# A change to a kernel

A Trainium2 kernel in raw Bass. Each change is traced through the code before it is run; then its result is given, and at the end why.

## The inputs

From the reference program:

~~~python
D_MODEL = 1024
BATCH = 1
SEQ = 1024
DEPTH = 2
GRID_W = 64
Q_BLOCK = 128
HEAD_DIM = 64
N_HEADS_A = 8
N_KV_A = 2
N_HEADS_B = 4
MLA_Q_RANK = 192
MLA_KV_RANK = 128
MLA_NOPE = 64
MLA_ROPE = 32
MLA_V = 64
N_HEADS_C = 4
DIFF_QK = 32
DIFF_V = 64
D_FF = 2816
CONV_W = 3
ROPE_BASE = 10000.0
EPS = 1e-6
A_WIDTH = N_HEADS_A * HEAD_DIM + 2 * N_KV_A * HEAD_DIM
B_WIDTH = MLA_Q_RANK + MLA_KV_RANK + MLA_ROPE
C_WIDTH = 2 * N_HEADS_C * 2 * DIFF_QK + N_HEADS_C * DIFF_V
IN_WIDTH = A_WIDTH + B_WIDTH + C_WIDTH
MIX_WIDTH = N_HEADS_A * HEAD_DIM + N_HEADS_B * MLA_V + N_HEADS_C * DIFF_V
kernel_name = 'hybrid_parallel_heads_encoder'
_drawn_inputs = setup_inputs
def setup_inputs(seed: int = 0) -> dict:
    key = jax.random.key(seed)
    ks = jax.random.split(key, 21)
    def nrm(k, shape, scale):
        return scale * jax.random.normal(k, shape, jnp.float32)
    def gain(k, shape):
        return 1.0 + 0.02 * jax.random.normal(k, shape, jnp.float32)
    L = DEPTH
    return dict(
        x=jax.random.normal(ks[0], (BATCH, SEQ, D_MODEL), jnp.float32),
        norm_attn=gain(ks[1], (L, D_MODEL)),
        w_in=nrm(ks[2], (L, D_MODEL, IN_WIDTH), D_MODEL ** -0.5),
        q_norm_a=gain(ks[3], (L, HEAD_DIM)),
        k_norm_a=gain(ks[4], (L, HEAD_DIM)),
        q_a_norm_b=gain(ks[5], (L, MLA_Q_RANK)),
        w_uq_b=nrm(ks[6], (L, MLA_Q_RANK, N_HEADS_B * (MLA_NOPE + MLA_ROPE)), MLA_Q_RANK ** -0.5),
        kv_a_norm_b=gain(ks[7], (L, MLA_KV_RANK)),
        w_ukv_b=nrm(ks[8], (L, MLA_KV_RANK, N_HEADS_B * (MLA_NOPE + MLA_V)), MLA_KV_RANK ** -0.5),
        lambda_q1_c=nrm(ks[9], (L, DIFF_QK), 0.1),
        lambda_k1_c=nrm(ks[10], (L, DIFF_QK), 0.1),
        lambda_q2_c=nrm(ks[11], (L, DIFF_QK), 0.1),
        lambda_k2_c=nrm(ks[12], (L, DIFF_QK), 0.1),
        subln_c=gain(ks[13], (L, DIFF_V)),
        w_out=nrm(ks[14], (L, MIX_WIDTH, D_MODEL), MIX_WIDTH ** -0.5),
        norm_ffn=gain(ks[15], (L, D_MODEL)),
        w_up=nrm(ks[16], (L, D_MODEL, 2 * D_FF), D_MODEL ** -0.5),
        conv_w=nrm(ks[17], (L, CONV_W, 2 * D_FF), CONV_W ** -0.5),
        conv_b=nrm(ks[18], (L, 2 * D_FF), 0.01),
        w_down=nrm(ks[19], (L, D_FF, D_MODEL), D_FF ** -0.5),
        final_norm=gain(ks[20], (D_MODEL,)),
    )
def setup_inputs(seed=0):
    import zlib
    import numpy as np
    out = dict(_drawn_inputs(seed))
    spreads = {}
    factors = {'norm_attn': 2.745,
     'q_norm_a': 8.0,
     'k_norm_a': 8.0,
     'q_a_norm_b': 8.0,
     'kv_a_norm_b': 8.0,
     'lambda_q1_c': 4.842,
     'lambda_k1_c': 8.0,
     'subln_c': 5.061,
     'norm_ffn': 2.681,
     'conv_b': 5.476,
     'final_norm': 2.952}
    for name, (base, spread) in spreads.items():
        noise = np.random.default_rng([zlib.crc32(name.encode()), seed]).standard_normal(out[name].shape)
        drawn = base * np.exp(spread * noise) if base else spread * noise
        out[name] = __import__('jax').numpy.asarray(drawn.astype(out[name].dtype))
    for name, factor in factors.items():
        out[name] = (out[name] * factor).astype(out[name].dtype)
    return out
~~~

## The kernel

This version passes the check below. Parts that the changes do not touch are left out, as marked.

~~~python
from contextlib import ExitStack
import numpy as np
import concourse.bass as bass
from concourse import mybir
F32 = mybir.dt.float32
F32R = mybir.dt.float32r
F16 = mybir.dt.float16
ALU = mybir.AluOpType
ACT = mybir.ActivationFunctionType
AX = mybir.AxisListType
P = 128
L, T, D = 2, 1024, 1024
KT = D // P
TT = T // P
# ... lines 15 to 20 left out
FT = FF // P
# ... lines 22 to 33 left out
ITEMS = [0, 1, 2, "uq", "ukv"] + list(range(3, NT))
NI = len(ITEMS)
# ... lines 36 to 55 left out
V_CONV = V_LAM + 4 * CQK
V_LI = V_CONV + 4 * 2 * FT
VW = V_LI + 2
C_ID, C_ONE, C_BLK, C_SC, C_EPS = 0, P, 2 * P, 3 * P, 3 * P + 4
# ... lines 60 to 90 left out
def build(nc, x_in, first_gain, w_in, w_uq, w_ukv, w_out, w_up, w_down, vecs, consts, dist, rope_a, rope_b, out):
# ... lines 92 to 100 left out
    with ctx:
# ... lines 102 to 107 left out
        xsum, xroot = (sb(ctx, n, [P, TT]) for n in ("xsum", "xroot"))
# ... lines 109 to 113 left out
        xinv, xinv_r = twin(ctx, "xinv", [P, TT])
        yroot, yinv = sb(ctx, "yroot", [P, TT]), sb(ctx, "yinv", [P, TT])
# ... lines 116 to 119 left out
        eps = cst[:, C_EPS:C_EPS + 1]
# ... lines 121 to 124 left out
        sq, r = sb(ph1, "sq", [P, T]), sb(ph1, "r", [P, T])
# ... lines 126 to 133 left out
        draw = sb(ph3, "draw", [P, 2, D])
        dnh, dnl = sb(ph3, "dnh", [P, 2, D], F32R), sb(ph3, "dnl", [P, 2, D], F32R)
# ... lines 136 to 149 left out
        vst1 = sb(ph2, "vst1", [P, TT, P], F32R)
        dtab = sb(ph2, "dtab", [P, DW + P], F16)
        ptf, ptf_r = twin(ph2, "ptf", [P, NPT, HALF])
        vfull0 = sb(ph2, "vfull0", [P, TT, P])
        prob1b = sb(ph2, "prob1b", [P, 2, T])
        vfull = [vfull0, sb(ph2, "vfull1", [P, TT, P])]
        prob, prob_r = twin(ph2, "prob", [P, 2, 4, T])
        vst = [sb(ph2, "vst0", [P, TT, P], F32R), vst1]
        nmx = sb(ph2, "nmx", [P, 2, 8])
        dinv, dinv_r = twin(ph2, "dinv", [P, 4])
        croot, cinv = sb(ph2, "croot", [P, 4 * TT]), sb(ph2, "cinv", [P, 4 * TT])
        rsum, rinv = sb(ph2, "rsum", [P, 2, 8]), sb(ph2, "rinv", [P, 2, 8])
        ph2.close()
        ps = ctx.enter_context(nc.psum_tensor("ps", [P, 8, HALF], F32))
        def sem(name):
            return ctx.enter_context(nc.semaphore(name))
        fence = sem("fence")
# ... lines 167 to 170 left out
        xt_done, xt_copied, x_root, x_inverted = sem("xt_done"), sem("xt_copied"), sem("x_root"), sem("x_inverted")
        x_in_full = [sem(f"x_in_full{m}") for m in range(TT)]
        x_final, x_squared, sq_added, xg_hi, xg_lo = (sem(n) for n in ("x_final", "x_squared", "sq_added", "xg_hi", "xg_lo"))
        aside_hi, aside_lo = sem("aside_hi"), sem("aside_lo")
        wraw_full = [sem("wraw_full0"), sem("wraw_full1")]
        w_hi, w_lo, proj_done, z_ready = sem("w_hi"), sem("w_lo"), sem("proj_done"), sem("z_ready")
# ... lines 177 to 200 left out
        def meet(eng, l, n):
            settle(eng)
            eng.drain().then_inc(fence, 1)
            eng.wait_ge(fence, l * 5 + 5 * n + 5)
# ... lines 205 to 220 left out
        RAWS = [raw_dmas(NI - 2 + (NI + p) % 2) for p in range(2)]
# ... lines 222 to 228 left out
        def ring(kind, a, s):
            slot = SLOT_OF[event_no(kind, a)]
            return rg[:, 2 * slot + s, :] if slot < 2 else xr[:, 2 * (slot - 2) + s, :]
        def out_no(t):
            return OUTS.index(t) + 1
        def job_no(kind, a):
            return JOB_LIST.index((kind, a))
        FREED = [x for x in JOB_LIST if x not in SPLITS or x == ("uq", 0)]
        def free_no(kind, a):
            return FREED.index((kind, a)) + 1
        READY = [x for x in JOB_LIST if x[0] not in ("scq", "sckv", "sa")]
        NR = len(READY)
        def ready_no(kind, a):
            return READY.index((kind, a))
        def item_no(t):
            return ITEMS.index(t)
        stage, stage_r = ([a[:, i, :] for a in four for i in range(2)] for four in ((z, e, ra, rb_), (z_r, e_r, ra_r, rb_r)))
        def down_part(l, g, j):
            last = l == L - 1 and isinstance(g, int) and g == GROUPS - 1
            return (j % KT, j // KT) if last else (j // 2, j % 2)
        def half(a, j):
            t, b = j % KT, j // KT
            return a[:, t, b * HALF:(b + 1) * HALF]
        def half_square(j):
            if j % KT == 0:
                return rstd[:, j // KT * HALF:(j // KT + 1) * HALF]
            return cv[:, j % 4 // 2, j % 2 * HALF:(j % 2 + 1) * HALF]
        def half_of(a, n):
            return a[:, n * HALF:(n + 1) * HALF]
        GAINED, GAINED_R = ([half_of(a, n) for a in (z_[:, 0, :], z_[:, 1, :], e_[:, 0, :], e_[:, 1, :], w[:, 0:T], w[:, T:2 * T]) for n in range(2)]
                            for z_, e_, w in ((z, e, wraw), (z_r, e_r, wraw_r)))
        SCALED = [half_of(a, n) for a in (u[:, 0, 0:T], u[:, 1, 0:T], sq3[:, :], sq[:, :], r[:, :]) for n in range(2)]
        def fin_bank(j):
            return ps[:, {8: 4, 9: 5, 10: 6, 11: 7, 15: 4}.get(j, 1 + j % 3), :]
# ... lines 263 to 269 stand in the diff
        LOADED0, VALUES0 = {}, {}
        for hh in range(0, NB + NC + NA, 2):
            g = HEADS[hh][0]
            LOADED0.setdefault(g, LOADED[0])
            VALUES0.setdefault(g, VALUES[0])
            for p in range(2):
                LOADED[p] += LOADS[g]
                VALUES[p] += 1 if g == "C" else 2
        def wslot(w, i):
            return w[:, i * KT * P:(i + 1) * KT * P]
        def up_weights(par):
            return ((w1h, w1l), (w0h, w0l))[par]
        def down_weights(g):
            if isinstance(g, int) and g == GROUPS - 1:
                return tuple(w[:, :].rearrange("p (f n) -> p f n", f=2) for w in up_weights(FT % 2))
            return dnh[:, :, :], dnl[:, :, :]
        def head(hh):
            return HEADS[hh]
        def unit(k, j=0):
            group = head(k // 2)[0]
            hh, u = j * 2 + k // 2, j * 4 + k
            tile = j + k // 4 - HEAD0[group] // 2
            return dict(group=group, par=k // 2 % 2, half=k % 2, u=u, hh=hh, h=hh - HEAD0[group], pair=tile, tile=tile + MIX0[group],
                        ab=u - (U_A - U_C) if group == "A" else u, items=8 if group == "C" else 4, k=k, item0=j * 16 + items_before(k))
        LOOP_0 = U_A
        LOOP_K = 4
        LOOPS = 3
        def ahead(y):
            return (2 if y["group"] == "C" else 1) if y["k"] >= 2 else 0
        def own_items(y):
            return y["items"] - ahead(y) if y else 0
        crep, crep_r = ([a[:, 2 * c:2 * c + 2, :].rearrange("p m n -> p (m n)") for c in range(2)] for a in (ptf, ptf_r))
        def second_map(q):
            return (prob1a, prob1b)[q // 2][:, q % 2, :]
# ... lines 304 to 337 left out
        def _(sp):
            sp.dma_start(cst[:, :], consts).then_inc(const_loaded, 16)
            sp.dma_start(gain0[:, :], first_gain).then_inc(const_loaded, 16)
            for m in range(TT):
                sp.dma_start(stage[m], x_in[m * P:(m + 1) * P, :]).then_inc(x_in_full[m], 16)
            def raw_load(l, n, wait=True):
                row = l
                if wait:
                    sp.wait_ge(w_lo, l * NI + n - 1)
# ... lines 347 to 352 left out
                elif it == "ukv":
# ... lines 354 to 359 left out
            for l in range(L):
# ... lines 361 to 365 left out
                def store_event(kind, a):
                    n = event_no(kind, a)
                    stored = ring_stored[SLOT_OF[n]]
                    if (kind, a) in WHOLE:
                        sp.wait_ge(job_free, l * len(FREED) + free_no(kind, a))
                        i = [t for t in range(NT) if TILES[t][0] == "vc"].index(a)
                        sp.dma_start(vc_d.rearrange("(m p) c -> p m c", p=P)[:, :, i * P:(i + 1) * P],
                                     ring(kind, a, 0).bitcast(F32).rearrange("p (m c) -> p m c", m=TT)).then_inc(stored, 16)
                        return
                    for s, ready in enumerate((split_hi, split_lo)):
                        sp.wait_ge(ready, l * len(SPLITS) + split_no(kind, a))
                        src = ring(kind, a, s).bitcast(F32)
                        if kind in ("tr", "tv"):
                            c0 = 0 if kind == "tv" else (1 + a) * P
                            sp.dma_start(v_d[s].rearrange("(m p) c -> p m c", p=P)[:, :, c0:c0 + P],
                                         src.rearrange("p (m c) -> p m c", m=TT)).then_inc(stored, 16)
                        elif kind == "uq":
                            dst = qr_d[s] if a == 0 else qn_d[s, (a - 1) * P:a * P, :]
                            sp.dma_start(dst, src).then_inc(stored, 16)
                        elif kind == "ukv":
                            sp.dma_start(kn_d[s, a * P:(a + 1) * P, :], src).then_inc(stored, 16)
                        elif kind == "kr":
# ... lines 388 to 393 left out
                def load_operands(hh):
# ... lines 395 to 404 left out
                    elif group == "B":
# ... lines 406 to 430 left out
                for t in range(NT):
                    while n < NI and n <= item_no(t) + (3 if t >= 4 else AHEAD.get(t, 2)):
# ... lines 433 to 458 left out
                sp.wait_ge(w_lo, (l + 1) * NI)
# ... lines 460 to 510 left out
        def _(pool):
            def add_squares(n0, s0, sq_bufs):
                for t in range(1, KT):
                    pool.wait_ge(x_squared, n0 + t + 1)
# ... lines 515 to 517 left out
            def lo_item(l, n):
                it, w = ITEMS[n], wslot(wraw, n % 2)
                pool.wait_ge(w_hi, l * NI + n + 1)
                if it == "uq":
                    pool.tensor_tensor(wql[:, 0, :], w[:, 0:384], wqh[:, 0, :].bitcast(F32), ALU.subtract)
                    pool.tensor_tensor(wql[:, 1, :], w[:, 384:768], wqh[:, 1, :].bitcast(F32), ALU.subtract).then_inc(w_lo, 1)
                elif it == "ukv":
                    pool.tensor_tensor(wkl[:, :], w[:, 0:512], wkh[:, :].bitcast(F32), ALU.subtract).then_inc(w_lo, 1)
                else:
                    pool.tensor_tensor(wslot(w0l, it % 2), w, wslot(w0h, it % 2).bitcast(F32), ALU.subtract).then_inc(w_lo, 1)
# ... lines 528 to 531 left out
            for l in range(L):
                for n in range(2, NI):
# ... lines 534 to 590 left out
                def add_square(t):
                    pool.wait_ge(x_squared, l * 16 + 8 + t + 1)
# ... lines 593 to 605 left out
                    for n in range(2):
                        lo_item(l + 1, n)
                    add_squares(l * 16 + 16, l * 14 + 14, [cv[:, 0, :], cv[:, 1, :]])
                    meet(pool, l, 1)
            n = 0
            for j in range(2 * KT):
                if j % KT in (0, KT - 1):
                    continue
                pool.wait_ge(half_squared, j + 1)
                if n:
                    pool.wait_ge(half_added, n)
                pool.tensor_tensor(half_square(j // KT * KT), half_square(j // KT * KT), half_square(j), ALU.add).then_inc(half_added, 1)
                n += 1
        @block.scalar
        def _(act):
            def gained(t, gain, final):
                act.wait_ge(*final)
                act.activation(xgh[:, t, :], xT[:, t, :], ACT.Identity, scale=gain[:, t:t + 1]).then_inc(xg_hi, 1)
            def square(t, final, s0, *bufs):
                act.wait_ge(*final)
                if t > len(bufs):
                    act.wait_ge(sq_added, s0 + t - len(bufs))
                act.activation(rstd[:, :] if t == 0 else bufs[t % len(bufs)], xT[:, t, :], ACT.Square).then_inc(x_squared, 1)
            def hi_item(l, n, wait=True):
                it, w = ITEMS[n], wslot(wraw, n % 2)
                act.wait_ge(wraw_full[n % 2], (l * RAWS[n % 2] + raw_dmas(n)) * 16)
                if it == "uq":
                    act.activation(wqh[:, 0, :], w[:, 0:384], ACT.Copy)
                    act.activation(wqh[:, 1, :], w[:, 384:768], ACT.Copy).then_inc(w_hi, 1)
                elif it == "ukv":
                    act.activation(wkh[:, :], w[:, 0:512], ACT.Copy).then_inc(w_hi, 1)
                else:
                    if wait:
                        act.wait_ge(proj_done, l * NT + it - 1)
# ... lines 640 to 660 stand in the diff
                    act.activation(two(dst), ps[:, 4 + 2 * (j % 2):6 + 2 * (j % 2), :], ACT.Sqrt, bias=bias, scale=scale).then_inc(job_free, 1)
                def ring_free(kind, a):
                    n = event_no(kind, a)
                    before = [m for m in range(n) if SLOT_OF[m] == SLOT_OF[n]]
                    if before:
                        act.wait_ge(ring_stored[SLOT_OF[n]], (l * RINGS[SLOT_OF[n]] + ring_dmas(before[-1])) * 16)
                    elif SLOT_OF[n] >= 2:
                        act.wait_ge(x_stored, l * 16 + 16)
                def hi_event(kind, a):
                    rows = slice(0, P)
                    if kind == "uq":
                        act.wait_ge(roped, l + 1)
                        src = e[:, 0, :]
                    elif kind == "kr":
                        act.wait_ge(out_ready, l * len(OUTS) + out_no(a))
                        src, rows = e[:, 1, :], slice(KR0, KR1)
                    else:
                        src = z[:, a % 2, :]
                        if a in OUTS:
                            act.wait_ge(out_ready, l * len(OUTS) + out_no(a))
                        else:
                            act.wait_ge(z_ready, l * NT + a + 1)
                    ring_free(kind, a)
                    act.activation(ring(kind, a, 0)[rows, :], src[rows, :], ACT.Copy).then_inc(split_hi, 1)
                def job(kind, a):
                    j = job_no(kind, a)
                    if kind in ("scq", "sckv", "sa"):
                        act.wait_ge(sq_free, l * len(SQUARED) + {"scq": 2, "sckv": 3}.get(kind) if kind != "sa" else l * len(SQUARED) + SQUARED.index(a) + 1)
                    else:
                        act.wait_ge(job_ready, l * NR + ready_no(kind, a) + 1)
                    src = ps[:, 4 + 2 * (j % 2):6 + 2 * (j % 2), :]
                    if kind == "sx" and l == 0:
                        act.activation(two(rstd[:, :]), src, ACT.Copy).then_inc(job_free, 1)
                    elif kind in ("sx", "scq", "sckv", "sa"):
                        if kind == "scq":
                            act.wait_ge(r_free, l + 1)
                        elif kind == "sckv":
                            act.wait_ge(latent_ready, l * 2 + 1)
                        elif kind == "sa" and a == A_TILES[0]:
                            act.wait_ge(latent_ready, l * 2 + 2)
                        elif kind == "sa":
# ... lines 702 to 705 left out
                        root(j, r[:, :], {"sx": 1.0 / D, "scq": 1.0 / QR, "sckv": 1.0 / KVR, "sa": 1.0 / HD}[kind])
                    elif kind == "uq" and a == 0:
                        act.activation(two(e[:, 0, :]), src, ACT.Copy, scale=SCALE_B).then_inc(job_free, 1)
                    elif kind == "uq":
                        ring_free(kind, a)
                        act.activation(two(ring(kind, a, 0)), src, ACT.Copy, scale=SCALE_B).then_inc(split_hi, 1)
                    elif kind == "ukv" and a < 2:
                        ring_free(kind, a)
                        act.activation(two(ring(kind, a, 0)), src, ACT.Copy).then_inc(split_hi, 1)
                    elif kind == "ukv":
                        act.wait_ge(split_lo, l * len(SPLITS) + (split_no("uq", 0) if a == 3 else split_no("kr", 1)))
                        act.activation(two(e[:, 3 - a, :]), src, ACT.Copy).then_inc(job_free, 1)
                    else:
                        ring_free(kind, a)
                        s4 = src.rearrange("p b (m c) -> p (b m) c", m=4)
                        dst = ring(kind, a, 0).rearrange("p (m c) -> p m c", m=TT)
# ... lines 722 to 725 left out
                def exp_item(x, i):
                    it, b = x["item0"] + i, x["half"]
                    act.wait_ge(max_done, l * NS + it + 1)
                    if x["group"] == "C":
# ... lines 730 to 738 left out
                        scale = -1.0
                    else:
                        dst, scale = prob[:, b, i, :], 1.0
                    act.activation(two(dst), score_banks(i), ACT.Exp, bias=nmx[:, b, i:i + 1],
                                   scale=scale, accum_out=rsum[:, b, i:i + 1]).then_inc(exp_done, 1)
                nxt = 2
                for t in range(NT):
                    while nxt < NI and nxt <= item_no(t) + AHEAD.get(t, 2):
# ... lines 747 to 764 left out
                    if t in SQUARED:
# ... lines 766 to 769 left out
                        act.activation(sq[0:rows, :], (ckv if t == 2 else z[:, t % 2, :])[0:rows, :], ACT.Square).then_inc(sq_ready, 1)
# ... lines 771 to 789 left out
                def act_unit(x, prev, nx, after):
                    for s in range(8):
# ... lines 792 to 808 left out
                        if x["k"] == NU - 1 and s < 2:
                            act.wait_ge(c_summed, l * 2 + s + 1)
                            act.activation(prob1b[:, s, :], prob1a[:, s, :], ACT.Square).then_inc(c_squared, 1)
                        if x["k"] == NU - 1 and s == 5:
                            act.wait_ge(c_stat, l * 2 + 2)
                            act.activation(croot[:, :], ps[:, 2, 0:4 * TT], ACT.Sqrt, bias=eps, scale=1.0 / HD).then_inc(c_root, 1)
                        if x["k"] == NU - 1 and s >= 6:
                            c = s - 6
                            act.wait_ge(c_inverted, l + 1)
                            act.activation(crep[c].rearrange("p (m n) -> p m n", n=HD), cinv[:, 2 * TT * c:2 * TT * (c + 1)].unsqueeze(2).to_broadcast([P, 2 * TT, HD]),
# ... lines 819 to 834 left out
                def hi_up(f, par):
# ... lines 836 to 838 left out
                    elif f == 1:
                        act.wait_ge(op_done, l * KT + KT)
                    act.activation(up_weights(par)[0][:, :], wraw[:, :], ACT.Copy).then_inc(up_hi, 1)
                def hi_down(g):
# ... lines 843 to 845 left out
                    elif not (isinstance(g, int) and g == 0):
# ... lines 847 to 849 left out
                for t in range(2, KT):
                    hi_out(t)
                    square(t - 2, (x_final, l * KT + KT + t - 2 + 1), l * 14 + 7, sq3[:, :])
                    if t - 2 < ASIDE:
                        act.activation(ah[:, QUAD - ASIDE + t - 2, :], xT[:, t - 2, :], ACT.Identity, scale=vec[:, V_FFN + t - 2:V_FFN + t - 1]).then_inc(aside_hi, 1)
                hi_up(0, 0)
                square(6, (x_final, l * KT + KT + 6 + 1), l * 14 + 7, sq3[:, :])
                act.wait_ge(op_done, l * KT + KT)
                for t in GAIN_ORDER:
                    gained(t, vec[:, V_FFN:V_FFN + KT], (x_final, l * KT + KT + t + 1))
                square(7, (x_final, l * KT + KT + 7 + 1), l * 14 + 7, sq3[:, :])
                hi_up(1, 1)
                act.wait_ge(stat_done, l + 1)
                act.activation(two(sq3[:, :]), ps[:, 6:8, :], ACT.Sqrt, bias=eps, scale=1.0 / D).then_inc(root_done, 1)
                hi_down(0)
                def mid_tap(f, c):
# ... lines 866 to 868 left out
                    act.activation(cv[:, c, :], u[:, c, 1:T + 1], ACT.Identity,
                                   scale=vec[:, bass.ds(f + (V_CONV + 2 * FT + c * FT), 1)],
                                   bias=vec[:, bass.ds(f + (V_CONV + 6 * FT + c * FT), 1)]).then_inc(tap_mid, 1)
# ... lines 872 to 879 left out
                def act_step(m, q):
# ... lines 881 to 886 left out
                    elif not (isinstance(f, int) and f == FT - 2):
# ... lines 888 to 897 left out
                        final = (y_done, (l + 1) * (16 * GROUPS) - 16 + 2 * t + 2)
                        gained(t, vec[:, V_NEXT:V_NEXT + KT], final)
                        square(t, final, l * 14 + 14, cv[:, 0, :], cv[:, 1, :])
                    meet(act, l, 1)
            def root_half(b):
                act.wait_ge(stat_done, L + b + 1)
                act.activation(yroot[:, 4 * b:4 * b + 4], ps[:, 0, 4 * b:4 * b + 4], ACT.Sqrt, bias=eps, scale=1.0 / D).then_inc(root_done, 1)
            for j in range(2 * KT):
                t = j % KT
                act.wait_ge(y_done, L * (16 * GROUPS) - 16 + j + 1)
                if j >= 4 and (j - 4) % KT == KT - 1:
                    act.wait_ge(stat_done, L + (j - 4) // KT + 1)
                elif j >= 4 and (j - 4) % KT:
                    act.wait_ge(half_added, (KT - 2) * ((j - 4) // KT) + (j - 4) % KT)
                act.activation(half_square(j), half(xT, j), ACT.Square).then_inc(half_squared, 1)
                if j >= len(GAINED):
                    act.wait_ge(fin_trans, j - len(GAINED) + 1)
                act.activation(GAINED[j % len(GAINED)], half(xT, j), ACT.Identity, scale=vec[:, V_NEXT + t:V_NEXT + t + 1]).then_inc(fin_ready, 1)
                if j == KT + 2:
                    root_half(0)
            root_half(1)
        @block.vector
        def _(dve):
            step = Steps(dve, dve_step)
            for s, n in ((pt_lo, PT_CREDIT), (exp_done, EXP_CREDIT), (av_done, AV_CREDIT), (o_read, O_CREDIT), (o_ready, O_CREDIT), (norm_copied, N_CREDIT), (mix_lo, MIX_CREDIT)):
                for c in range(n):
                    dve.memset(small[64:65, 6:7], 0.0).then_inc(s, 1)
                    dve.wait_ge(s, c + 1)
            def lo_gained(t, n, gain):
                dve.wait_ge(xg_hi, n)
                dve.scalar_tensor_tensor(xgl[:, t, :], xT[:, t, :], gain[:, t:t + 1], xgh[:, t, :].bitcast(F32),
                                         ALU.mult, ALU.subtract).then_inc(xg_lo, 1)
            dve.wait_ge(const_loaded, 32)
            def first_copy(t):
# ... lines 932 to 941 stand in the diff
            for t in range(KT):
# ... lines 943 to 950 stand in the diff
                def evacuate(t):
                    dve.wait_ge(proj_done, l * NT + t + 1)
                    zz = ckv if t == 2 else z[:, t % 2, :]
                    if t == 2:
                        dve.wait_ge(x_stored, l * 16 + 16)
                    if ("z", t - 2) in SPLITS:
                        dve.wait_ge(split_lo, l * len(SPLITS) + split_no("z", t - 2))
                    if t == 14:
                        dve.wait_ge(job_ready, l * NR + ready_no("tv", 12) + 1)
                    if t == 1:
                        dve.tensor_tensor(two(z[0:CQ1, 1, :]), ps[0:CQ1, 2:4, :], two(rstd[0:CQ1, :]), ALU.mult)
                        dve.tensor_tensor(two(e[KR0:KR1, 1, :]), ps[KR0:KR1, 2:4, :], two(rstd[KR0:KR1, :]), ALU.mult).then_inc(z_ready, 1)
                        dve.wait_ge(z_ready, l * NT + t + 1)
                        return
                    for b in range(2):
                        src, dst, rs = ps[:, 2 * (t % 2) + b, :], zz[:, b * HALF:(b + 1) * HALF], rstd[:, b * HALF:(b + 1) * HALF]
                        if TILES[t][0] == "cq_":
                            i = C_TILES.index(t) // 2
                            ins = dve.scalar_tensor_tensor(dst, src, cst[:, C_SC + i:C_SC + i + 1], rs, ALU.mult, ALU.mult)
                        else:
                            ins = dve.tensor_tensor(dst, src, rs, ALU.mult)
                    ins.then_inc(z_ready, 1)
                    dve.wait_ge(z_ready, l * NT + t + 1)
                def rope(v, tab, r0, r1, shift, other):
                    mask = [j // (2 * shift) * 2 * shift + (j + shift) % (2 * shift) for j in range(32)]
                    settle(dve)
                    step(dve.stream_shuffle(other[r0:r1, :], v[r0:r1, :], mask))
                    step(dve.tensor_tensor(other[r0:r1, :], other[r0:r1, :], tab[r0:r1, 1, :], ALU.mult))
                    step(dve.tensor_tensor(v[r0:r1, :], v[r0:r1, :], tab[r0:r1, 0, :], ALU.mult))
                    return dve.tensor_tensor(v[r0:r1, :], v[r0:r1, :], other[r0:r1, :], ALU.add)
                def latent(t, slot, gain, rows):
                    zz = ckv if t == 2 else z[0:rows, t, :]
                    step(dve.scalar_tensor_tensor(zz, zz, gain, r[0:rows, :], ALU.mult, ALU.mult))
                    step(dve.tensor_copy(ch[0:rows, slot, :], zz))
# ... lines 985 to 988 left out
                def lo_event(kind, a):
# ... lines 990 to 997 left out
                    elif kind == "ukv":
                        ins = dve.tensor_tensor(two(lo), src, two(hi.bitcast(F32)), ALU.subtract)
                    elif kind in ("tr", "tv"):
                        ins = dve.tensor_tensor(lo.rearrange("p (m c) -> p m c", m=TT), src.rearrange("p b (m c) -> p (b m) c", m=4),
                                                hi.bitcast(F32).rearrange("p (m c) -> p m c", m=TT), ALU.subtract)
# ... lines 1003 to 1007 left out
                def per_head(t):
# ... lines 1009 to 1011 left out
                    step(dve.reciprocal(r[:, :], r[:, :]))
# ... lines 1013 to 1031 left out
                else:
                    dve.reciprocal(rstd[:, :], r[:, :]).then_inc(r_free, 1)
# ... lines 1034 to 1044 left out
                step(dve.reciprocal(r[:, :], r[:, :]))
# ... lines 1046 to 1050 left out
                step(dve.reciprocal(r[:, :], r[:, :]))
# ... lines 1052 to 1078 left out
                def mix_maps(x, i):
# ... lines 1080 to 1082 left out
                    step(dve.reciprocal(rinv[:, b, c], rsum[:, b, c]))
# ... lines 1084 to 1090 left out
                def reciprocal_sums(x):
# ... lines 1092 to 1096 left out
                    dve.reciprocal(dinv[:, 0:4], sums).then_inc(dinv_done, 1)
# ... lines 1098 to 1107 left out
                def dve_unit(x, prev, nx, after):
                    for s in range(8):
# ... lines 1110 to 1125 left out
                        if x["k"] == NU - 1 and s == 5:
                            dve.wait_ge(c_root, l + 1)
                            dve.reciprocal(cinv[:, :], croot[:, :]).then_inc(c_inverted, 1)
# ... lines 1129 to 1145 left out
                for t in range(KT):
                    dve.wait_ge(op_done, l * KT + t + 1)
                    dve.wait_ge(x_back[t], l * 16 + 16)
                    dve.tensor_tensor(two(xT[:, t, :]), ps[:, 2 * (t % 2):2 * (t % 2) + 2, :], two(xT[:, t, :]), ALU.add).then_inc(x_final, 1)
# ... lines 1150 to 1156 left out
                dve.reciprocal(rstd[:, :], sq3[:, :]).then_inc(rstd_done, 1)
# ... lines 1158 to 1230 left out
                def scale_half(j):
                    b = j // KT
                    dve.wait_ge(fin_trans, j + 1)
                    if j >= len(SCALED):
                        dve.wait_ge(out_stored[j % len(SCALED)], 16 * (j // len(SCALED)))
                    dve.tensor_tensor(SCALED[j % len(SCALED)].rearrange("p (m d) -> p m d", m=4), fin_bank(j).rearrange("p (m d) -> p m d", m=4),
                                      yinv[:, 4 * b:4 * b + 4].unsqueeze(2).to_broadcast([P, 4, P]), ALU.mult).then_inc(fin_copied, 1)
                def invert_half(b):
                    dve.wait_ge(root_done, L + b + 1)
                    dve.reciprocal(yinv[:, 4 * b:4 * b + 4], yroot[:, 4 * b:4 * b + 4]).then_inc(rstd_done, 1)
                    dve.wait_ge(rstd_done, L + b + 1)
                for j in range(16):
                    add_down(GROUPS - 1, j)
                    if l < L - 1 and j % 2:
                        dve.wait_ge(y_done, l * (16 * GROUPS) + 16 * (GROUPS - 1) + j + 1)
                        if j > 2:
                            lo_gained(j // 2 - 1, l * 16 + 16 + j // 2, vec[:, V_NEXT:V_NEXT + KT])
                    if l == L - 1 and j >= KT + 3:
                        if j == KT + 3:
                            invert_half(0)
                        scale_half(j - KT - 3)
                if l < L - 1:
                    lo_gained(KT - 1, l * 16 + 24, vec[:, V_NEXT:V_NEXT + KT])
                    meet(dve, l, 1)
            for j in range(5, KT):
                scale_half(j)
            invert_half(1)
            for j in range(KT, 2 * KT):
                scale_half(j)
        @block.tensor
        def _(pe):
            pe.wait_ge(const_loaded, 32)
            pe.wait_ge(ident_rounded, 1)
# ... lines 1264 to 1283 stand in the diff
                        ins = pe.matmul(outs[b], a, x_[:, b * HALF:(b + 1) * HALF], start=start and n == 0, stop=stop and n == 2)
# ... lines 1285 to 1303 stand in the diff
                    ins.then_inc(proj_done, 1)
                def bank(j, b):
                    return ps[:, 4 + 2 * (j % 2) + b, :]
                def squares_sum(j, n, lhsT, src, start, stop):
                    pe.wait_ge(sq_ready, l * len(SQUARED) + n + 1)
                    for b in range(2):
                        ins = pe.matmul(bank(j, b), lhsT, src[:, b * HALF:(b + 1) * HALF], start=start, stop=stop)
                    return ins
                def job(kind, a):
                    j = job_no(kind, a)
                    if j >= 2:
                        if JOB_LIST[j - 2] in FREED:
                            pe.wait_ge(job_free, l * len(FREED) + free_no(*JOB_LIST[j - 2]))
                        else:
                            pe.wait_ge(split_lo, l * len(SPLITS) + split_no(*JOB_LIST[j - 2]))
                    if kind == "sx" and l == 0:
                        pe.wait_ge(xt_copied, KT // 2)
                        pe.wait_ge(x_inverted, 1)
                        for m in range(TT):
                            ins = turned(ps[:, 4 + m // 4, m % 4 * P:(m % 4 + 1) * P], xinv_r[:, m:m + 1].to_broadcast([P, P]))
                    elif kind == "sx":
                        pe.wait_ge(sq_added, l * 14 + 7)
                        for b in range(2):
                            ins = pe.matmul(bank(j, b), ones, rstd[:, b * HALF:(b + 1) * HALF], start=True, stop=True)
                    elif kind == "scq":
                        squares_sum(j, 1, ones[0:64, :], sq[0:64, :], False, True).then_inc(sq_free, 1)
                        ins = None
                    elif kind in ("sckv", "sa"):
                        n = 2 if kind == "sckv" else SQUARED.index(a)
                        squares_sum(j, n, ones if kind == "sckv" else blk, sq[:, :], True, True).then_inc(sq_free, 1)
                        ins = None
                    elif kind == "uq":
                        if a == 0:
                            pe.wait_ge(w_lo, l * NI + item_no("uq") + 1)
# ... lines 1338 to 1343 left out
                    elif kind == "ukv":
                        if a == 0:
                            pe.wait_ge(w_lo, l * NI + item_no("ukv") + 1)
# ... lines 1347 to 1349 left out
                    else:
                        if kind == "tr":
                            pe.wait_ge(job_free, l * len(FREED) + free_no("ukv", 2 + a))
                            src = e_r[:, 1 - a, :]
                        else:
                            pe.wait_ge(z_ready, l * NT + a + 1)
                            src = z_r[:, a % 2, :]
                        for m in range(TT):
                            ins = turned(ps[:, 4 + 2 * (j % 2) + m // 4, (m % 4) * P:(m % 4 + 1) * P], src[:, m * P:(m + 1) * P])
                    if ins is not None:
                        ins.then_inc(job_ready, 1)
                def score_item(x, i):
                    it, st, b = x["item0"] + i, stack[x["par"]], x["half"]
                    if i == 0 and x["half"] == 0:
                        g = x["group"]
                        pe.wait_ge(stack_full[x["par"]], (l * LOADED[0] + LOADED0[g] + LOADS[g] + x["pair"] * LOADS[g]) * 16)
                    if x["k"] == 0 and i < 2:
                        pe.wait_ge(z_ready, l * NT + NT - 1 + i)
                    pe.wait_ge(exp_done, l * NS + it - 1 + EXP_CREDIT)
                    qt = i // 2 if x["group"] == "C" else i
                    c0 = b * HALF + qt * P
                    if x["group"] == "A":
                        rows, terms = P, ((0, 1), (0, 2))
                    elif x["group"] == "B":
                        rows, terms = 96, ((0, 2), (1, 2), (0, 3))
                    else:
                        rows, terms = P, ((2 * (i % 2), 2 * (i % 2) + 1),)
                    for n, (q, k) in enumerate(terms):
                        for kh in range(2):
                            ins = pe.matmul(score_banks(i)[:, kh, :], st[q][0:rows, c0:c0 + P], st[k][0:rows, kh * HALF:(kh + 1) * HALF],
                                            start=n == 0, stop=n == len(terms) - 1)
                    ins.then_inc(scores_done, 1)
                for t in range(NT):
                    project(t)
# ... lines 1384 to 1389 stand in the diff
                    for kind, a in JOBS.get(t, []):
                        job(kind, a)
                def transposed_free(x, prev, s):
                    y, n = (x, s - 1) if s >= 2 else (prev, s + 7)
                    if y is None:
                        return
                    if y["group"] == "C":
                        pe.wait_ge(pt_hi, l * (8 * NU) + y["u"] * 8 + n)
                    else:
                        pe.wait_ge(pt_lo, l * (8 * NAB) + y["ab"] * 8 + n + PT_CREDIT)
                def value_product(x, s):
                    b, v = x["half"], vst[x["par"]]
                    if s == 0:
                        pe.wait_ge(norm_copied, l * NU + x["u"] + N_CREDIT)
                        if x["half"] == 0:
                            g, n = x["group"], 1 if x["group"] == "C" else 2
                            pe.wait_ge(v_full[x["par"]], (l * VALUES[0] + VALUES0[g] + n + x["pair"] * n) * 16)
                    if x["group"] == "C":
                        pe.wait_ge(pt_hi, l * (8 * NU) + x["u"] * 8 + s + 1)
                        pe.matmul(ps[:, 6 + b, :], vfull[x["par"]][:, s, :], ptf[:, s % NPT, :],
                                  start=s == 0, stop=s == 7).then_inc(av_done, 1)
                        return
                    pe.wait_ge(pt_lo, l * (8 * NAB) + x["ab"] * 8 + s + 1 + PT_CREDIT)
                    pe.matmul(ps[:, 6 + b, :], v[:, s, :], pth[:, s % NPT, :], start=s == 0, stop=False)
                    pe.matmul(ps[:, 6 + b, :], v[:, s, :], ptl[:, s % NPT, :], start=False, stop=s == 7).then_inc(av_done, 1)
                def sum_squares_c(c):
                    pe.wait_ge(c_squared, l * 2 + c + 1)
                    for m in range(TT):
                        o = 2 * (c * TT + m)
                        ins = pe.matmul(ps[:, 2, o:o + 2], prob1b[:, c, m * P:(m + 1) * P], blk[:, 0:P:HD], start=True, stop=True)
                    ins.then_inc(c_stat, 1)
                def spread_c(c):
                    pe.wait_ge(c_repeated, l * 2 + c + 1)
                    for m in range(TT):
                        ins = turned(ps[:, 2 * c + m // 4, m % 4 * P:(m % 4 + 1) * P], crep_r[c][:, m * P:(m + 1) * P])
                    ins.then_inc(c_spread, 1)
                def pe_unit(x, prev, nx, after):
                    b = x["half"]
                    for s in range(8):
# ... lines 1429 to 1439 left out
                        for m in range(4):
                            ins = turned(ps[:, 4 + s % 2, m * P:(m + 1) * P], prob_r[:, b, m, s * P:(s + 1) * P])
# ... lines 1442 to 1444 left out
                        elif prev:
                            value_product(prev, 8 + s - LAG)
                        if s == 6:
# ... lines 1448 to 1450 left out
                            elif prev:
                                pe.wait_ge(o_read, l * NAB + prev["ab"] + 1 + O_CREDIT)
                            for m in range(4):
                                ins = turned(ps[:, 7 - b, m * P:(m + 1) * P], dinv_r[:, m:m + 1].to_broadcast([P, P]))
# ... lines 1455 to 1466 left out
                def out_tile(t):
# ... lines 1468 to 1471 left out
                    else:
                        pe.wait_ge(x_final, l * KT + KT + t - 1)
# ... lines 1474 to 1485 left out
                def up(f, par):
# ... lines 1487 to 1489 left out
                    if first and f == 0:
                        for k in range(KT):
# ... lines 1492 to 1494 left out
                            else:
                                pe.wait_ge(xg_lo, l * 16 + 8 + k - ASIDE + 1)
                                xh, xl = xgh[:, k, :], xgl[:, k, :]
                            for c in range(2):
                                if k == 0:
                                    pe.wait_ge(x_final, l * KT + KT + KT - 1 + c)
# ... lines 1501 to 1508 left out
                    if first and f == 1:
                        pe.wait_ge(xg_lo, l * 16 + 8 + KT)
                    base = 4 if first and f == 1 else 0
                    for c in range(2):
# ... lines 1513 to 1515 left out
                        elif first and f == 2:
# ... lines 1517 to 1526 left out
                def down(g, slot, j0, j1):
# ... lines 1528 to 1530 left out
                    for j in range(j0, j1):
# ... lines 1532 to 1539 left out
                        if l == L - 1 and isinstance(g, int) and g == GROUPS - 1:
                            if j == KT + 2:
                                stat_half(0)
                            elif j > KT + 2:
# ... lines 1544 to 1551 left out
                def fin_transpose(j):
# ... lines 1553 to 1555 left out
                    elif j >= 3:
                        pe.wait_ge(fin_copied, {12: 7, 13: 8, 14: 6, 15: 9}.get(j, j - 2))
                    for m in range(4):
                        ins = turned(fin_bank(j)[:, m * P:(m + 1) * P], GAINED_R[j % len(GAINED)][:, m * P:(m + 1) * P])
                    ins.then_inc(fin_trans, 1)
                def pe_step(m, q):
# ... lines 1562 to 1568 left out
                    elif isinstance(f, int) and f == FT - 1:
                        down(GROUPS - 2, (2 * GROUPS - 4) % QUAD, 0, 16)
                    elif not (isinstance(f, int) and f in (1, FT - 2)):
# ... lines 1572 to 1575 left out
                if l < L - 1:
                    pe.drain().then_inc(fence, 1)
# ... lines 1578 to 1609 left out
def kernel(**inputs):
# ... lines 1611 to 1641 left out
    arrays = dict(x=a["x"].reshape(T, D), first_gain=columns(norms[0]), w_in=np.ascontiguousarray(w_in), w_uq=np.ascontiguousarray(w_uq), w_ukv=np.ascontiguousarray(w_ukv),
# ... lines 1643 to 1645 left out
    out = nc.dram_tensor("out_0", (T, D), F32, kind="ExternalOutput").ap()
    build(nc, *aps, out)
    res = run_bass_kernel_spmd(nc, [{f"in_{k}": v for k, v in arrays.items()}], core_ids=[0])
    return res.results[0]["out_0"].reshape(1, T, D)
~~~

## The check

Each version is built for the chip and then run in the instruction-level simulator with its race detector on. The run must end, and the outputs must be finite and agree with the reference within bounds. A version can fail by a data race, a semaphore race, a deadlock, NaN or inf, wrong values, a read of memory that it has not written, or a refusal by the build. The simulator fills memory that was never written with NaN and refuses most reads of bytes that still belong to an earlier tile.

## Change 1, to the kernel above

~~~diff
--- before.py
+++ after.py
@@ -263,7 +263,7 @@
         def score_banks(i):
             return ps[:, 2 * ((i + 1) % 2):2 * ((i + 1) % 2) + 2, :]
         def first_banks(t):
-            return ps[:, 2 * (t % 4):2 * (t % 4) + 2, :]
+            return ps[:, 2 + 2 * (t % 3):4 + 2 * (t % 3), :]
         def two(ap):
             return ap.rearrange("p (b n) -> p b n", b=2)
         LOADED, VALUES = [0, 0], [0, 0]
@@ -640,21 +640,20 @@
                     act.activation(wslot(w0h, it % 2), w, ACT.Copy).then_inc(w_hi, 1)
             act.wait_ge(const_loaded, 32)
             act.activation(ident_r[:, :], ident, ACT.Copy).then_inc(ident_rounded, 1)
+            for m in range(TT):
+                act.wait_ge(x_in_full[m], 16)
+                if m >= 2:
+                    act.wait_ge(x_squared, m - 1)
+                act.activation((sq, r)[m % 2][:, :], stage[m], ACT.Square, accum_out=xsum[:, m:m + 1]).then_inc(x_squared, 1)
+            act.wait_ge(x_squared, TT)
+            act.activation(xroot[:, :], xsum[:, :], ACT.Sqrt, bias=eps, scale=1.0 / D).then_inc(x_root, 1)
             for t in range(KT):
-                if t < KT // 2:
-                    act.wait_ge(x_final, t + 1)
-                else:
-                    act.wait_ge(xt_done, t + 1)
+                act.wait_ge(xt_done, t + 1)
                 act.activation(two(xgh[:, t, :]), first_banks(t), ACT.Identity, scale=gain0[:, t:t + 1]).then_inc(xg_hi, 1)
                 if t >= KT // 2:
                     act.activation(two(xT[:, t, :]), first_banks(t), ACT.Copy).then_inc(xt_copied, 1)
                 if t < 2:
                     hi_item(0, t, wait=False)
-            for m in range(TT):
-                act.wait_ge(x_in_full[m], 16)
-                act.activation(stage[m], stage[m], ACT.Square, accum_out=xsum[:, m:m + 1]).then_inc(x_squared, 1)
-            act.wait_ge(x_squared, TT)
-            act.activation(xroot[:, :], xsum[:, :], ACT.Sqrt, bias=eps, scale=1.0 / D).then_inc(x_root, 1)
             meet(act, 0, 0)
             for l in range(L):
                 def root(j, dst, scale, bias=eps):
@@ -932,10 +931,7 @@
                 dve.wait_ge(xt_done, t + 1)
                 dve.tensor_copy(two(xT[:, t, :]), first_banks(t)).then_inc(x_final, 1)
             def first_lo(t):
-                if t < KT // 2:
-                    dve.wait_ge(xg_hi, t + 1)
-                else:
-                    dve.wait_ge(xt_copied, t - 3)
+                dve.wait_ge(xg_hi, t + 1)
                 dve.scalar_tensor_tensor(two(xgl[:, t, :]), first_banks(t), gain0[:, t:t + 1], two(xgh[:, t, :].bitcast(F32)),
                                          ALU.mult, ALU.subtract).then_inc(xg_lo, 1)
             first_copy(0)
@@ -943,8 +939,9 @@
                 if t + 1 < KT // 2:
                     first_copy(t + 1)
                 first_lo(t)
-            dve.wait_ge(x_root, 1)
-            dve.reciprocal(xinv[:, :], xroot[:, :]).then_inc(x_inverted, 1)
+                if t == 0:
+                    dve.wait_ge(x_root, 1)
+                    dve.reciprocal(xinv[:, :], xroot[:, :]).then_inc(x_inverted, 1)
             dve.sem_inc(x_final, KT // 2)
             meet(dve, 0, 0)
             for l in range(L):
@@ -1264,20 +1261,22 @@
             def turned(dst, src):
                 return pe.transpose(dst.bitcast(F32R), src, ident_r[:, :])
             def first_transpose(t, m):
-                return turned(ps[:, 2 * (t % 4) + m // 4, m % 4 * P:(m % 4 + 1) * P], stage_r[m][:, t * P:(t + 1) * P])
+                return turned(ps[:, 2 + 2 * (t % 3) + m // 4, m % 4 * P:(m % 4 + 1) * P], stage_r[m][:, t * P:(t + 1) * P])
             for m in range(TT):
                 pe.wait_ge(x_in_full[m], 16)
-                for t in range(KT // 2):
+                for t in range(3):
                     ins = first_transpose(t, m)
                     if m == TT - 1:
                         ins.then_inc(xt_done, 1)
-            for t in range(KT // 2, KT):
-                pe.wait_ge(x_final, t - 3)
-                pe.wait_ge(xg_lo, t - 3)
+            def later_transpose(t):
+                if t - 3 < KT // 2:
+                    pe.wait_ge(x_final, t - 2)
+                else:
+                    pe.wait_ge(xt_copied, t - 3 - KT // 2 + 1)
+                pe.wait_ge(xg_lo, t - 2)
                 for m in range(TT):
                     ins = first_transpose(t, m)
                 ins.then_inc(xt_done, 1)
-            pe.drain().then_inc(fence, 1)
             def three(outs, wh_, wl_, xh, xl, start, stop):
                 for n, (a, x_) in enumerate(((wh_, xh), (wl_, xh), (wh_, xl))):
                     for b in range(2):
@@ -1285,19 +1284,21 @@
                 return ins
             for l in range(L):
                 def project(t):
-                    pe.wait_ge(w_lo, l * NI + item_no(t) + 1)
+                    if t:
+                        pe.wait_ge(w_lo, l * NI + item_no(t) + 1)
                     if t >= 2:
                         pe.wait_ge(z_ready, l * NT + t - 1)
-                    if t == 0 and l == 0:
-                        pe.wait_ge(xg_lo, 5)
-                        pe.wait_ge(xt_copied, 1)
-                    elif t == 0:
+                    if t == 0 and l > 0:
                         pe.wait_ge(x_final, l * KT + KT)
                     elif t == 1 and l == 0:
                         pe.wait_ge(xt_copied, KT // 2)
                     outs = [ps[:, 2 * (t % 2) + b, :] for b in range(2)]
                     for k in range(KT):
+                        if t == 0 and l == 0 and k + 3 < KT:
+                            later_transpose(k + 3)
                         if t == 0:
+                            if k == 0:
+                                pe.wait_ge(w_lo, l * NI + item_no(t) + 1)
                             pe.wait_ge(xg_lo, l * 16 + k + 1)
                         ins = three(outs, wslot(w0h, t % 2)[:, k * P:(k + 1) * P], wslot(w0l, t % 2)[:, k * P:(k + 1) * P],
                                     xgh[:, k, :], xgl[:, k, :], k == 0, k == KT - 1)
@@ -1384,6 +1385,8 @@
                     if t == NT - 1:
                         score_item(unit(0), 0)
                     if t == 0:
+                        if l == 0:
+                            pe.drain().then_inc(fence, 1)
                         pe.wait_ge(fence, l * 5 + 5)
                     if t == 1:
                         squares_sum(job_no("scq", 0), 0, ones, sq[:, :], True, False).then_inc(sq_free, 1)
~~~

### Trace

1. The hunks in order:
 - `first_banks(t)` goes from four bank pairs starting at bank 0 to three pairs: 2-3, 4-5, 6-7.
 - ACT prologue: the squares move first and write `sq`/`r` instead of `stage[m]`. The t loop drops its wait on `x_final` for t < 4.
 - DVE `first_lo`: the wait on `xt_copied` for t >= 4 becomes `xg_hi, t + 1`.
 - DVE: the reciprocal into `xinv` moves inside the loop, after `first_lo(0)`.
 - PE: `first_transpose` uses the new banks, three tiles go up front, and `later_transpose` holds the other five. The `drain` for `fence` leaves this place.
 - `project(0)` at l = 0 interleaves `later_transpose(k + 3)`. Its waits on `w_lo` and `xg_lo` move into the k loop.
 - The drain and fence increment now follow `project(0)` in layer 0.

2. Bank map: t = 0..7 use pairs 2, 4, 6, 2, 4, 6, 2, 4 (first bank of each). `project(0)` accumulates in `outs = [ps[:, 0], ps[:, 1]]`, so the products and transposes share no bank. The highest slice is 6:8, which lies inside the eight banks.

3. ACT squares: m = 0 writes `sq`, m = 1 writes `r`, and m = 2 writes `sq` after `x_squared >= 1`, which the first square supplies. m = 7 waits for 6, so the square of m = 5 into `r` is complete. Eight increments still result, so the later `l * 16 + 8` offsets hold. The stage is no longer overwritten, so PE transposes and ACT squares only read it, each after `x_in_full[m]`. Sqrt waits for `x_squared` 8 before reading `xsum`. Whether `sq` or `r` overlaps an early DMA target depends on left-out allocation lines; nothing printed shows it.

4. Can the interleaving deadlock?
 - PE k = 0 calls `later_transpose(3)`: it waits for `x_final >= 1` and `xg_lo >= 1`. DVE gives the first from `first_copy(0)`. The second comes from `first_lo(0)`, preceded by `first_copy(1)`, which needs `xt_done` 2. The prologue increments reach 3.
 - DVE then waits for `x_root`, which needs only input DMAs and ACT.
 - `first_copy(3)`, run at DVE t = 2, needs `xt_done` 4, issued at PE k = 0 before the `w_lo` wait.
 - k = 2 calls tile 5, needing `x_final` 3 and `xg_lo` 3; both follow tile 3 only.
 - k = 3 calls tile 6, needing 4 and 4.
 - k = 4 calls tile 7: `xt_copied >= 1` and `xg_lo >= 5`, both from tile 4, transposed at k = 1.
 - `w_lo` 1 needs `hi_item(0, 0)`, which ACT issues after its t = 0 activation, plus the Pool subtraction.
 No cycle appears in the printed lines.

5. Fence: PE increments it after `project(0)` and before its own `wait_ge(fence, l * 5 + 5)`. The others meet after their prologues, and PE needs from them `xg_lo` up to 8, `w_lo` 1 and copies, all before their meets. The Pool and SP lead-in is left out. The later drain also keeps stage reads ahead of post-fence writes.

6. Bank reuse by PE: tile 3 overwrites pair 2-3 after `x_final` 1 and `xg_lo` 1. The ACT reader of tile 0 is covered because `first_lo(0)` waited for `xg_hi` 1. Tile 7 overwrites pair 4-5 after `xt_copied` 1 and `xg_lo` 5, covering all readers of tile 4. `project(1)` into banks 2-3 follows `xt_copied` 4 and, through `project(0)`, `xg_lo` 8. The `sx` job into 4-5 also waits for `xt_copied` 4. Writes against reads are therefore ordered.

7. Are the readers of one pair ordered against each other? For t = 0, ACT now has `act.wait_ge(xt_done, t + 1)` and then reads `first_banks(t)` into `xgh`. DVE has `dve.wait_ge(xt_done, t + 1)` and then `tensor_copy` from the same `first_banks(t)`. The common release is `xt_done` 1. ACT has first to finish its squares, so at t = 0 timing probably separates them, but no semaphore does. At t = 3 both engines wait for `xt_done` 4: ACT's read of pair 2-3 and DVE's `first_copy(3)` again have no edge. The removed `x_final` wait was that edge.

8. For t = 4 ACT issues two reads of pair 4-5: the gained activation (increments `xg_hi` to 5), then the Copy into `xT` (increments `xt_copied` to 1). DVE's `first_lo(4)` now waits only for `xg_hi` 5, the very event behind which ACT's Copy follows directly. DVE's read of banks 4-5 therefore runs alongside ACT's Copy from the same banks and partitions. The same holds for t = 5, 6 and 7. The old `xt_copied, t - 3` wait put DVE after that Copy.

9. Does a pair of reads matter? The Trainium skill, under PSUM bank collisions, says that ScalarE and VectorE on one bank and quadrant at once raise `PSUM_COLLISION`, reads against reads included, and that colliding readers mostly get wrong data. It asks for semaphore guards by bank and quadrant. Both accesses span all 128 partitions and both banks, so no quadrant separates them. The data dependency alone (`xgh` before `xgl`) does not cover the second ACT read.

10. The rest: `x_inverted` still reaches 1 after `x_root`, and `xinv` is read by PE after that wait. `sem_inc(x_final, KT // 2)` still follows the four copies, so x_final reaches 8. The `xg_lo` waits in `project(0)` rise from 1 to 8 as before.

11. Weighing: counts, bank reuse and progress hold. The fault is the unordered pair of PSUM reads by ACT and DVE, possible for tiles 0 to 3 and close to unavoidable for tiles 4 to 7. It is met in the prologue, before any output. The forecast is a bank conflict reported as a race; the remaining doubt is whether the detector counts two reads.

Verdict before the run: it fails with a data race (chance of passing: 20 in 100).

### Result

The version failed with a data race.

~~~text
PsumBankConflict: PSUM bank conflict (core 0): Activation READ(ps) and the earlier DVE READ(ps) both use PSUM bank 2, partitions 0-31, and nothing orders them: the earlier instruction is DVE instruction #15 and engine Activation is only synchronized with DVE instructions through #0.
Prior Instruction I-5407 : DVE TensorCopy wait:S[xt_done]>=1 out=[dt.float32@xT_set:[[8192, 128], [1, 1024]]] in=[dt.float32@ps_set+1024:[[4096, 128], [1, 1024]]]  update:S[x_final]++1
Current Instruction I-1776 : ACT Activation wait:S[xt_done]>=1 out=[dt.float32r@xgh_set:[[8192, 128], [1, 1024]]] in=[dt.float32@ps_set+1024:[[4096, 128], [1, 1024]], 0, dt.float32@gain0_set:[[8, 128], [1, 1]], 0] func=ActivationFunctionType.Identity  update:S[xg_hi]++1
~~~

## Trying a fix

Step 7 found this fault: for tile 0, DVE's TensorCopy (#15) and ACT's Activation both wait only for `xt_done` 1 and read bank 2, partitions 0-31. Both reads need an order; step 8's `first_lo` slip on tiles 4 to 7 is mended too.

~~~diff
--- before.py
+++ after.py
@@ -649,5 +649,8 @@
             act.activation(xroot[:, :], xsum[:, :], ACT.Sqrt, bias=eps, scale=1.0 / D).then_inc(x_root, 1)
             for t in range(KT):
-                act.wait_ge(xt_done, t + 1)
+                if t < KT // 2:
+                    act.wait_ge(x_final, t + 1)
+                else:
+                    act.wait_ge(xt_done, t + 1)
                 act.activation(two(xgh[:, t, :]), first_banks(t), ACT.Identity, scale=gain0[:, t:t + 1]).then_inc(xg_hi, 1)
                 if t >= KT // 2:
@@ -932,5 +935,8 @@
                 dve.tensor_copy(two(xT[:, t, :]), first_banks(t)).then_inc(x_final, 1)
             def first_lo(t):
-                dve.wait_ge(xg_hi, t + 1)
+                if t < KT // 2:
+                    dve.wait_ge(xg_hi, t + 1)
+                else:
+                    dve.wait_ge(xt_copied, t - 3)
                 dve.scalar_tensor_tensor(two(xgl[:, t, :]), first_banks(t), gain0[:, t:t + 1], two(xgh[:, t, :].bitcast(F32)),
                                          ALU.mult, ALU.subtract).then_inc(xg_lo, 1)
~~~

Tiles 0 to 3 now read in the order DVE copy, ACT gain, DVE `first_lo`; tiles 4 to 7 finish both ACT reads before `first_lo`. The added waits close no cycle: `first_copy(t)` precedes `first_lo(t)`, and `xt_copied` needs only ACT and the transpose. Counts and banks stay. The remaining risk is a hidden fault in the moved squares into `sq` and `r`, or in the left-out SP and Pool lead-in before the later fence. Chance of passing: 85 in 100.

The patched version passed the check.

The pass confirms that both orders together satisfy the detector and close no cycle; the patched version was not run on a chip. It cures the fault. The `first_lo` hunk was not tested alone. The forecast's "`xt_copied` needs only ACT and the transpose" is false: ACT reaches tile 4 after waiting for DVE's `x_final` 1 to 4, and the transposes wait for `xg_lo`. The remark on the SP and Pool lead-in rested on left-out lines.

## Why change 1 failed

The deciding rule comes from the message and from the Trainium skill's PSUM page: two engines on one bank and quadrant need an order, even if both read. Before the change, ACT's `x_final` wait for t < 4 and DVE's `xt_copied` wait for t >= 4 supplied it. By that page the fault is real on a chip too, if the reads overlap. At t = 0 ACT's earlier squares may separate them; for tiles 4 to 7 an overlap is likely.

The trace in hindsight. The forecast was right, and step 7 decided it. Step 8 adds the pairs of tiles 4 to 7, which the patched version also orders. Step 1 is loose in saying that the `xg_lo` wait moves into the k loop: the wait for `l * 16 + k + 1` already stood there, and the waits for `xg_lo` 5 and `xt_copied` 1 ahead of the loop were dropped. Step 4's "both follow tile 3 only" holds for `xg_lo` 3 but not for `x_final` 3: `first_copy(2)` gives that after `xt_done` 3, from the three tiles transposed up front. The result settles the doubt in step 11: the detector does count two reads. The patched version keeps the interleaved transposes, the moved drain and the new square targets, so in the simulator its pass also settles the progress and fence questions of steps 4 and 5 and the allocation doubt of step 3, which rested on left-out lines. The phrase "close to unavoidable" in step 11 is a timing guess that no run tested.

To carry over. When a change reorders a prologue and replaces waits between ScalarE and VectorE, list every access by both engines to each PSUM bank and 32-partition quadrant, and check that semaphores, directly or through a chain, order each pair of accesses from different engines, reads against reads included. A wait for the first of two consecutive reads on one engine does not cover the second.
